# A change to a kernel

A Trainium2 kernel in raw Bass. Each change is traced through the code before it is run; then its result is given, and at the end why.

## The inputs

From the reference program:

~~~python
D_MODEL = 1024
BATCH = 1
SEQ = 1024
DEPTH = 1
DEC_BATCH = 8
DEC_SEQ = 1
PAST_LEN = 8192
PAGE_SIZE = 128
MIX_WIDTH = D_MODEL
SSM_WIDTH = MIX_WIDTH // 2
CONV_WIDTH = MIX_WIDTH - SSM_WIDTH
SSM_GROUP = 16
N_SSM_GROUPS = SSM_WIDTH // SSM_GROUP
SSM_STATE = 64
CONV_K = 3
CONV_HEADS = 8
D_FF = 2816
IN_PROJ_WIDTH = SSM_WIDTH + 3 * CONV_WIDTH
EPS = 1e-6
DT_MIN = 1e-3
DT_MAX = 1e-1
kernel_name = "hymba_s5_shortconv_macaron_step"
~~~

The reference program's inputs, by name, type and shape:

~~~text
x_prompt: float32 [1, 1024, 1024]
x_sample: float32 [8, 1, 1024]
state_ssm_re: float32 [1, 8, 32, 64]
state_ssm_im: float32 [1, 8, 32, 64]
state_conv: float32 [1, 8, 2, 512]
ffn1_norm: float32 [1, 1024]
ffn1_w_gate: float32 [1, 1024, 2816]
ffn1_w_up: float32 [1, 1024, 2816]
ffn1_w_down: float32 [1, 2816, 1024]
mix_norm: float32 [1, 1024]
w_in: float32 [1, 1024, 2048]
ssm_lambda_re: float32 [1, 32, 64]
ssm_lambda_im: float32 [1, 32, 64]
ssm_log_dt: float32 [1, 32]
ssm_b_re: float32 [1, 32, 64, 16]
ssm_b_im: float32 [1, 32, 64, 16]
ssm_c_re: float32 [1, 32, 16, 64]
ssm_c_im: float32 [1, 32, 16, 64]
ssm_d: float32 [1, 512]
ssm_w_glu: float32 [1, 512, 512]
ssm_b_glu: float32 [1, 512]
conv_w: float32 [1, 3, 512]
w_out: float32 [1, 1024, 1024]
ffn2_norm: float32 [1, 1024]
ffn2_w_gate: float32 [1, 1024, 2816]
ffn2_w_up: float32 [1, 1024, 2816]
ffn2_w_down: float32 [1, 2816, 1024]
final_norm: float32 [1024]
~~~

## The kernel

This version passes the check below. Parts that the changes do not touch are left out, as marked.

~~~python
from contextlib import ExitStack
import numpy as np
import concourse.bass as bass
from concourse import mybir
F32 = mybir.dt.float32
F32R = mybir.dt.float32r
ALU = mybir.AluOpType
ACT = mybir.ActivationFunctionType
P = 128
D = 1024
DC = D // P
SEQ = 1024
DEC = 8
S8 = 8
NK = SEQ // S8
NT = SEQ + DEC
TB = 3
TW = NT // TB
QW = TW // 4
XN = TB * DC
FF = 2816
NF = FF // P
W = 512
WC = W // P
G = 32
GP = G // 2
C16 = 16
NS = 64
EPS = 1e-6
UC = DEC + NK + DEC
XC = DEC + 1 + NK + DEC
YC = DEC + NK
# ... lines 33 to 37 left out
class Unit:
    def __init__(self, slot, before):
        self.slot, self.before = slot, before
    def full(self, bank):
        return 3 * self.before + bank + 1
    def at(self, step):
        return Unit(self.slot, self.before + step)
def plan():
    units, used, weights, loaded = {}, [0, 0], {}, [0, 0, 0]
    def weigh(name, slot, times=1):
        weights[name] = (slot, loaded[slot])
        loaded[slot] += times
    def add(name, slot, weighted=False, times=1, weights_in=None):
# ... lines 51 to 58 left out
    for j, slot in enumerate((2, 1, 0, 1)):
# ... lines 60 to 91 left out
UNITS, WEIGHTS = plan()
# ... lines 93 to 99 left out
DOWN1, DOWNC, DOWNS, DOWN2 = 0, NF, NF + WC, NF + 2 * WC
# ... lines 101 to 104 left out
    return WEIGHTS[special[d]] if isinstance(d, int) and d in special else (2, d)
# ... lines 106 to 108 left out
def hybrid_trunk(nc, a, o):
    ctx = ExitStack()
    def sb(name, shape, dt=F32, stack=ctx):
        return stack.enter_context(nc.sbuf_tensor(name, shape, dt))
    def sem(name):
        return ctx.enter_context(nc.semaphore(name))
    def dram(name, shape):
        return nc.dram_tensor(name, shape, F32, kind="Internal").ap()
    with ctx:
# ... lines 118 to 137 left out
        DT = sb("DT", [32, GP])
        DM = sb("DM", [32, C16])
        st = ExitStack()
# ... lines 141 to 147 left out
        st = ExitStack()
        PROD = sb("PROD", [P, 2, GP, C16], F32, st)
        st.close()
        CARR = sb("CARR", [P, 2, P], F32, st)
        CBUF = sb("CBUF", [16, W], F32, st)
        st.close()
        R = sb("R", [P, NT])
        V = R
        st = ExitStack()
# ... lines 157 to 169 stand in the diff
        ZL = sb("ZL", [P, WC, NT], F32R, st)
        st.close()
        XH = sb("XH", [P, DC, NT], F32R)
        XL = sb("XL", [P, DC, NT], F32R)
        st = ExitStack()
        X = sb("X", [P, S8, D], F32, st)
        st.close()
        CA = sb("CA", [P, GP, 2, 9 * C16], F32, st)
        BD = sb("BD", [P, GP, 2, 2 * C16], F32, st)
        st2 = ExitStack()
        CL = sb("CL", [P, 2, 4, P], F32, st2)
        st2.close()
        BS = sb("BS", [P, GP, 2, P], F32, st)
        st.close()
# ... lines 184 to 190 stand in the diff
        VPRE = sb("VPRE", [P, 2, NK], F32, st)
        DNEW = sb("DNEW", [P, 2, P], F32, st)
        st.close()
# ... lines 194 to 196 left out
        st.close()
# ... lines 198 to 200 left out
        AB = [[ctx.enter_context(nc.psum_tensor(f"bank{s}{b}", [P, 512], F32)) for b in range(3)] for s in range(2)]
# ... lines 202 to 204 left out
        CAD = dram("ca_scratch", [P, GP * 2, 9 * C16])
        T0D = dram("t0_scratch", [P, GP, 2, P])
        banks_full = [sem("banks_full_0"), sem("banks_full_1")]
        banks_free = [sem("banks_free_0"), sem("banks_free_1")]
        raw_full = [sem(f"raw_full_{s}") for s in range(3)]
        w_hi = [sem(f"w_hi_{s}") for s in range(3)]
        w_split = [sem(f"w_split_{s}") for s in range(3)]
# ... lines 212 to 216 left out
        x_in = [sem(f"x_in_{s}") for s in range(S8 + 1)]
# ... lines 218 to 227 left out
        xn_low = [sem("xn_low_pool"), sem("xn_low_dve")]
# ... lines 229 to 252 left out
        kt_done = sem("kt_done")
        dt_k = sem("dt_k")
        t0_out = sem("t0_out")
        u_out = [sem(f"u_out_{j}") for j in range(WC)]
        u_zero = sem("u_zero")
        u_in = sem("u_in")
        carr_in = sem("carr_in")
        cbt_done = sem("cbt_done")
# ... lines 261 to 267 stand in the diff
        z_hi = sem("z_hi")
        z_ready = sem("z_ready")
# ... lines 270 to 275 left out
        def cols(tb):
            return slice(tb * TW, (tb + 1) * TW)
        def ring(i):
            return (S, T)[i % 6 // 3][:, (i % 3) * TW:(i % 3 + 1) * TW]
        def x_bank(s):
            if s < 6:
# ... lines 282 to 292 stand in the diff
        def take(eng, unit, bank=0):
            if isinstance(unit.before, int) and 3 * unit.before + bank == 0:
                return
            eng.wait_ge(banks_free[unit.slot], 3 * unit.before + bank)
        def last_tile(d):
            return TILES * (d + 1)
        x_rows = a["x_prompt"].rearrange("b (k s) d -> (b k) s d", s=S8)
        xs_rows = a["x_sample"].rearrange("b t d -> (b t) d")
        w_in = a["w_in"][0]
        def columns(w, n, k=DC):
# ... lines 303 to 313 left out
        def _(sp):
            def load(slot, n, src):
                if not (isinstance(n, int) and n == 0):
                    sp.wait_ge(w_split[slot], n)
# ... lines 318 to 330 left out
            sp.dma_start(XD[:, :], xs_rows).then_inc(x_in[S8], 16)
# ... lines 332 to 349 left out
            def store_u(j):
                unit = UNITS[("u", j)]
                sp.wait_ge(banks_free[unit.slot], unit.full(2))
                sp.dma_start(UD[j * P:(j + 1) * P, :], (S, T)[j % 2][:, :]).then_inc(u_out[j], 16)
            load_named(("u", 2))
            load(2, DOWNC, down_rows(a["w_out"][0], WC))
# ... lines 356 to 358 left out
            store_u(1)
            load_named(("gc", 0))
# ... lines 361 to 371 stand in the diff
            ug = UD.rearrange("(g c) n -> c g n", c=C16)
            for s in range(S8):
                sp.dma_start(U[s * C16:(s + 1) * C16, :, DEC:DEC + NK], ug[:, :, s * NK:(s + 1) * NK]).then_inc(u_in, 16)
# ... lines 375 to 395 stand in the diff
                sp.wait_ge(banks_free[unit.slot], unit.full(2))
                zg = ZD[j * P:(j + 1) * P, :].rearrange("(g c) n -> c g n", c=C16)
                for t in range(S8):
                    sp.dma_start(zg[:, :, t * NK:(t + 1) * NK],
                                 Z[t * C16:(t + 1) * C16, j % 2, :, DEC:YC]).then_inc(z_out[j], 16)
                with nc.allow_non_contiguous_dma(reason="32 bytes a row, small"):
                    sp.dma_start(zg[:, :, SEQ:NT], Z[0:C16, j % 2, :, 0:DEC]).then_inc(z_out[j], 16)
            unit = UNITS["states"]
            sp.wait_ge(banks_full[unit.slot], unit.full(2))
# ... lines 405 to 412 left out
            sp.dma_start(o["conv_sample"][0, :, 1, :], VO[0:DEC, :]).then_inc(small_out, 16)
            sp.dma_start(o["conv_prompt"][0, 0], VO[DEC:DEC + 2, :]).then_inc(small_out, 16)
# ... lines 415 to 425 left out
            for s in range(S8 + 1):
# ... lines 427 to 429 left out
                else:
                    sp.dma_start(o["y_sample"].rearrange("b t d -> (b t) d"), OUT[0:DEC, s % 2, :]).then_inc(y_out[s % 2], 16)
# ... lines 432 to 434 left out
        def _(pe):
# ... lines 436 to 439 left out
            def bank_wait(unit, b):
                if isinstance(unit.before, int) and unit.before == 0:
                    return
                pe.wait_ge(banks_free[unit.slot], 3 * unit.before + b - 2)
# ... lines 444 to 454 left out
            def down_start(d):
                slot, n = down_weights(d)
                pe.wait_ge(w_split[slot], n + 1)
            def down_block(d, par, tb):
                pe.wait_ge(h_ready, 3 * d + tb + 1)
                for j in range(DC):
                    down_tile(d, par, tb, j)
            def project(unit, weight, xh=XH, xl=XL, k=DC, x_wait=None, down=None):
                slot, number = weight
                pe.wait_ge(w_split[slot], number + 1)
                if down is not None:
                    down_start(down[0])
                for tb in range(TB):
# ... lines 468 to 472 left out
                    out = AB[unit.slot][tb][:, 0:TW]
                    for c in range(k):
                        m = slice(c * P, (c + 1) * P)
                        last = product3(out, WH[:, slot, m], WL[:, slot, m], xh[:, c, cols(tb)],
                                        xl[:, c, cols(tb)], c == 0, c == k - 1)
                        if c == k - 1:
                            last.then_inc(banks_full[unit.slot], 1)
# ... lines 480 to 491 stand in the diff
                                pe.wait_ge(*low_count(k, DC * tb + c))
                            for n in group:
                                slot = weights[n][0]
                                last = product3(AB[units[n].slot][tb][:, 0:TW], WH[:, slot, m], WL[:, slot, m],
# ... lines 496 to 503 stand in the diff
                for q in range(4):
                    at = tb * TW + q * QW
                    last = pe.matmul(AB[1][tb][0:QW, TW + q:TW + q + 1], R[:, at:at + QW], ONES[:, 0:1],
                                     start=True, stop=True)
                last.then_inc(sums_done, 1)
            def norm_spread(k, tb):
                for q in range(4):
                    at = tb * TW + q * QW
                    pe.wait_ge(diag_done, 4 * (TB * (k - 1) + tb) + q + 1)
                    last = pe.matmul(AB[1][tb][:, q * QW:(q + 1) * QW], ONES[0:QW, :], R[0:QW, at:at + QW],
                                     start=True, stop=True)
                last.then_inc(spread_full, 1)
            def last_down(d, free, k):
                down_start(d)
                for tb in range(TB):
                    pe.wait_ge(h_ready, 3 * d + tb + 1)
                    for j in range(DC):
# ... lines 521 to 529 stand in the diff
                if between is not None:
                    between()
                def step(f, par):
                    project(ug.at(f), (0, f + GATE[which]))
                    project(uu.at(f), (1, f + UP[which]), down=(f + (down - 1), par))
                step(1, 0)
                step(2, 1)
                with pe.Fori(1, (NF - 2) // 2) as i:
                    step(i * 2 + 1, 0)
                    step(i * 2 + 2, 1)
                step(NF - 1, 0)
# ... lines 541 to 553 left out
            def x_spread(s):
                m = P if s < S8 else DEC
                bank, earlier = x_bank(s)
                if earlier is not None:
                    pe.wait_ge(spread_free, earlier + 1)
                pe.wait_ge(diag_x, s + 1)
                pe.matmul(bank[:, 0:m], ONES[0:m, :], R[0:m, s * P:s * P + m], start=True, stop=True
                          ).then_inc(spread_full, 1)
            def x_next(transposes, spreads):
                for s in transposes:
                    x_transpose(s)
                for s in spreads:
                    x_spread(s)
            def parameters():
                pe.wait_ge(par_set, 3)
                pe.wait_ge(xt_free, 2 * (S8 + 1))
# ... lines 570 to 574 left out
                    for q in range(4):
                        last = pe.transpose(DB[1 - ri][:, q * P:(q + 1) * P], CL[:, ri, q, :], IDENT[:, :])
                    last.then_inc(par_full, 1)
# ... lines 578 to 586 stand in the diff
                project(UNITS[("u", j)], WEIGHTS[("u", j)])
            pe.wait_ge(disc_p, 4)
            for n in range(8):
# ... lines 590 to 594 left out
                last.then_inc(banks_full[unit.slot], 1)
            for n in range(8, 12):
# ... lines 597 to 603 left out
                last.then_inc(banks_full[unit.slot], 1)
# ... lines 605 to 609 left out
            last.then_inc(banks_full[unit.slot], 3)
# ... lines 611 to 615 left out
            last.then_inc(banks_full[unit.slot], 3)
            for c in range(WC):
# ... lines 618 to 620 left out
                if c == 0:
                    pe.wait_ge(u_in, 16 * 10)
                    for n, items in enumerate(V_BANKS):
                        unit, b = UNITS[("v", n // 3)], n % 3
                        bank_wait(unit, b)
                        for q, i in enumerate(items):
                            ri, g = divmod(i, GP)
                            for g2 in range(2):
                                half = slice(g2 * NS, (g2 + 1) * NS)
# ... lines 630 to 647 stand in the diff
            for ri in range(2):
                pe.transpose(AB[unit.slot][0][:, ri * P:(ri + 1) * P], DNEW[:, ri, :], IDENT[:, :])
                last = pe.transpose(AB[unit.slot][0][0:GP, (2 + ri) * P:(3 + ri) * P],
                                    XS[:, ri * GP:(ri + 1) * GP, DEC + NK], IDENT[:, :])
            last.then_inc(banks_full[unit.slot], 3)
            unit = UNITS["vout"]
            bank_wait(unit, 2)
            pe.wait_ge(conv_step, 10 * WC)
# ... lines 656 to 664 stand in the diff
                project(UNITS[("glu", j)], WEIGHTS[("glu", j)], ZH, ZL, WC, x_wait=zw if j == 0 else None)
                if j >= 1:
                    down_start(DOWNS + j - 1)
                    for tb in range(TB):
                        down_block(DOWNS + j - 1, (j - 1) % 2, tb)
            after = last_down(DOWNS + 3, UNITS[("glu", 3)], 2)
            ffn("2", DOWN2, 2, after, None)
# ... lines 672 to 675 left out
            for s in range(S8 + 1):
# ... lines 677 to 684 left out
                last.then_inc(banks_full[unit.slot], 3)
        @block.scalar
        def _(act):
            def split_hi(slot, n, k=DC, unit=None, down=None):
                act.wait_ge(raw_full[slot], (n + 1) * 16)
                if unit is not None:
                    act.wait_ge(banks_full[unit.slot], unit.full(2))
                if down is not None:
                    act.wait_ge(down_full, last_tile(down))
                act.activation(WH[:, slot, 0:k * P], RAW[:, slot, 0:k * P], ACT.Copy).then_inc(w_hi[slot], 1)
            def h_hi(d, par, tb, wait):
# ... lines 696 to 698 left out
                act.activation(HH[:, par, cols(tb)], T[:, cols(tb)], ACT.Copy).then_inc(hi_done, 1)
            def upper(k, i):
                tb, c = divmod(i, DC)
                act.wait_ge(xn_tmp, XN * k + i + 1)
                act.activation(XH[:, c, cols(tb)], ring(i), ACT.Copy).then_inc(xn_hi, 1)
            def spread(n, columns, src):
                act.wait_ge(spread_full, n + 1)
                act.activation(R[:, columns], src, ACT.Copy).then_inc(spread_free, 1)
            def norm(k, d, free_unit):
                def squares(tb, first, last):
                    for c in range(first, last):
                        i = DC * tb + c
                        act.wait_ge(down_free, TILES * d + DC * tb + c + 1)
                        if i >= 3:
                            block, q = divmod(i - 3, DC)
                            act.wait_ge(acc_done, (DC - 1) * (TB * (k - 1) + block) + max(q, 1))
                        act.activation(SQ[:, (i % 3) * TW:(i % 3 + 1) * TW], HT[:, c, cols(tb)], ACT.Square
                                       ).then_inc(sq_done, 1)
                def root(tb):
                    n = TB * (k - 1) + tb
                    act.wait_ge(sums_done, n + 1)
                    act.activation(RQ[:, n, :], AB[1][tb][0:QW, TW:TW + 4], ACT.Sqrt, bias=EPSC[0:QW, :],
                                   scale=1.0 / D).then_inc(rt_done, 1)
                def spread_block(tb):
                    spread(S8 + 1 + TB * (k - 1) + tb, cols(tb), AB[1][tb][:, 0:TW])
                def uppers(first, last):
                    for i in range(first, last):
                        upper(k, i)
                squares(0, 0, DC)
                squares(1, 0, 5)
                root(0)
                squares(1, 5, DC)
                squares(2, 0, 1)
                spread_block(0)
# ... lines 733 to 746 stand in the diff
                def silu(f, blocks=range(TB)):
                    for tb in blocks:
                        act.wait_ge(banks_full[0], ug.at(f).full(tb))
                        if not (isinstance(f, int) and f == 0):
                            act.wait_ge(banks_free[1], uu.at(f - 1).full(tb))
# ... lines 752 to 754 left out
                        act.activation(S[:, cols(tb)], AB[0][tb][:, 0:TW], ACT.Silu).then_inc(banks_free[0], 1)
                def uppers(f, par):
                    for tb in range(TB):
                        h_hi(f + down, par, tb, (banks_free[1], uu.at(f).full(tb)))
# ... lines 759 to 791 left out
            def x_rms(s):
                src, m = (X[:, s, :], P) if s < S8 else (XD[:, :], DEC)
                act.wait_ge(x_in[s], 16)
                if s > 0:
                    act.wait_ge(sq_x, s)
                act.activation(JUNK[0:m, :], src, ACT.Square, accum_out=SS[0:m, s, 0:1]).then_inc(sq_x, 1)
                act.wait_ge(sq_x, s + 1)
                act.activation(RS[0:m, s:s + 1], SS[0:m, s, 0:1], ACT.Sqrt, bias=EPSC[0:m, :], scale=1.0 / D
                               ).then_inc(sqrt_x, 1)
            def x_spread(s):
                m = P if s < S8 else DEC
                spread(s, slice(s * P, s * P + m), x_bank(s)[0][:, 0:m])
            x_rms(0)
# ... lines 805 to 816 stand in the diff
            x_spread(5)
            for i in range(DC, 2 * DC):
                upper(0, i)
            x_rms(7)
            x_rms(8)
            for s in range(6, S8 + 1):
                x_spread(s)
# ... lines 824 to 830 left out
            def evict(unit, tb, dst):
                act.wait_ge(banks_full[unit.slot], unit.full(tb))
                take(act, unit, tb)
                act.activation(dst[:, cols(tb)], AB[unit.slot][tb][:, 0:TW], ACT.Copy).then_inc(banks_free[unit.slot], 1)
            def next_split(name):
                i = WEIGHTED.index(name)
                slot, number = WEIGHTS[name]
# ... lines 838 to 854 left out
            act.wait_ge(down_full, last_tile(DOWN1 + NF - 1))
            for n in range(12):
                unit, b = UNITS[("tab", n // 3)], n % 3
                act.wait_ge(banks_full[unit.slot], unit.full(b))
                take(act, unit, b)
                if n < 8:
                    act.activation(WT[:, 2 * n:2 * n + 2, :, :].rearrange("p g r n -> p (g r n)"), AB[unit.slot][b][:, :],
                                   ACT.Copy).then_inc(banks_free[unit.slot], 1)
                else:
                    if n == 8:
                        act.wait_ge(disc_p, 5)
                    src = AB[unit.slot][b][0:32, :].rearrange("p (g n) -> p g n", n=P)
                    act.activation(KT[:, 4 * (n - 8):4 * (n - 7), 7 * C16:], src, ACT.Copy
                                   ).then_inc(banks_free[unit.slot], 1)
# ... lines 869 to 879 stand in the diff
            act.activation(CBT[:, :, :].rearrange("p j n -> p (j n)"), AB[unit.slot][0][:, 0:64], ACT.Copy
                           ).then_inc(banks_free[unit.slot], 3)
            for c in range(WC):
                names = [("xc", c), ("gc", c), ("gb", c)]
# ... lines 884 to 888 left out
                else:
                    act.wait_ge(banks_free[UNITS[("gc", c - 1)].slot], UNITS[("gc", c - 1)].full(2))
                for tb in range(TB):
                    evict(unit, tb, S)
                next_split(WEIGHTED[i + 2])
# ... lines 894 to 899 stand in the diff
                        take(act, vu, b)
                        src = AB[vu.slot][b][:, 0:len(items) * YC].rearrange("p (q n) -> p q n", n=YC)
                        act.activation(XS[:, items[0]:items[-1] + 1, DEC + 1:XC], src, ACT.Copy
                                       ).then_inc(banks_free[vu.slot], 2 if n == len(V_BANKS) - 1 else 1)
                for tb in range(TB):
                    h_hi(DOWNC + c, c % 2, tb, (banks_free[unit.slot], unit.full(tb)))
# ... lines 906 to 908 left out
            for j in range(WC):
# ... lines 910 to 912 left out
                for b, items in enumerate(Y_BANKS):
                    act.wait_ge(banks_full[unit.slot], unit.full(b))
                    take(act, unit, b)
                    act.activation(Z[:, j % 2, items[0]:items[-1] + 1, :].rearrange("p g n -> p (g n)"),
                                   AB[unit.slot][b][:, 0:len(items) * YC], ACT.Gelu_apprx_tanh
                                   ).then_inc(banks_free[unit.slot], 1)
            unit = UNITS["states"]
            act.wait_ge(banks_full[unit.slot], unit.full(2))
            take(act, unit)
            act.activation(STO[:, 0:2, :].rearrange("p r n -> p (r n)"), AB[unit.slot][0][:, 0:2 * P], ACT.Copy)
            act.activation(STO[0:GP, 2:4, :].rearrange("p r n -> p (r n)"), AB[unit.slot][0][0:GP, 2 * P:4 * P], ACT.Copy
                           ).then_inc(banks_free[unit.slot], 3)
            act.wait_ge(banks_free[unit.slot], unit.full(2))
            act.nop().then_inc(st_out, 1)
            unit = UNITS["vout"]
            act.wait_ge(banks_full[unit.slot], unit.full(2))
            take(act, unit)
            act.activation(VO[:, :], AB[unit.slot][0][0:16, :], ACT.Copy).then_inc(banks_free[unit.slot], 3)
            act.wait_ge(banks_free[unit.slot], unit.full(2))
            act.nop().then_inc(st_out, 1)
            y3 = UNITS[("y", 3)]
            for tb in range(TB):
                for j in range(WC):
# ... lines 936 to 938 left out
                    act.activation(ZH[:, j, cols(tb)], ZT[:, j, cols(tb)], ACT.Copy).then_inc(z_hi, 1)
            split_hi(2, DOWNS, down=DOWNS - 1)
            for j in range(WC):
                unit = UNITS[("glu", j)]
                for tb in range(TB):
                    act.wait_ge(banks_full[unit.slot], unit.full(tb))
# ... lines 945 to 962 left out
            for s in range(S8 + 1):
                unit = UNITS[("out", s)]
                m = NK if s < S8 else DEC
                act.wait_ge(banks_full[unit.slot], unit.full(2))
# ... lines 967 to 975 left out
        def _(dve):
            def f(t):
                return t.bitcast(F32)
            def split_lo(slot, n, k=DC):
                dve.wait_ge(w_hi[slot], n + 1)
                dve.tensor_tensor(WL[:, slot, 0:k * P], RAW[:, slot, 0:k * P], f(WH[:, slot, 0:k * P]), ALU.subtract
                                  ).then_inc(w_split[slot], 1)
# ... lines 983 to 986 left out
            def add_tile(d, tb, j, scale):
                dve.wait_ge(down_full, TILES * d + DC * tb + j + 1)
                ht = HT[:, j, cols(tb)]
                if scale == 1.0:
                    ins = dve.tensor_tensor(ht, DB[(DC * tb + j) % 2][:, 0:TW], ht, ALU.add)
                else:
                    ins = dve.scalar_tensor_tensor(ht, DB[(DC * tb + j) % 2][:, 0:TW], scale, ht, ALU.mult, ALU.add)
# ... lines 994 to 1003 left out
            def lower(k, i):
                tb, c = divmod(i, DC)
# ... lines 1006 to 1018 stand in the diff
                    dve.reciprocal(RQ[:, n, :], RQ[:, n, :]).then_inc(rcp_done, 1)
                    dve.wait_ge(rcp_done, n + 1)
                    for q in range(4):
                        at = tb * TW + q * QW
                        dve.tensor_scalar(R[0:QW, at:at + QW], IDENT[0:QW, 0:QW], RQ[:, n, q:q + 1], None, ALU.mult
                                          ).then_inc(diag_done, 1)
# ... lines 1025 to 1036 stand in the diff
                ug, uu = UNITS["gate" + which], UNITS["up" + which]
                wg, wu = GATE[which], UP[which]
                def mul(n, tb):
                    if isinstance(n, int) and n == 0:
                        take(dve, uu, tb)
                    dve.wait_ge(banks_full[1], uu.at(n).full(tb))
                    dve.wait_ge(banks_free[0], ug.at(n).full(tb))
# ... lines 1044 to 1047 left out
                    dve.tensor_tensor(T[:, cols(tb)], AB[1][tb][:, 0:TW], S[:, cols(tb)], ALU.mult
                                      ).then_inc(banks_free[1], 1)
# ... lines 1050 to 1086 left out
            def parameters():
# ... lines 1088 to 1092 left out
                dve.nop().then_inc(par_free, 1)
                for ri in range(2):
                    dve.wait_ge(par_full, 2 + ri)
                    for g2 in range(2):
                        half = slice(g2 * NS, (g2 + 1) * NS)
                        src = DB[1 - ri][half, :].rearrange("p (g e c) -> p g e c", e=2, c=C16)[:, :, g2, :]
                        dve.tensor_scalar(CA[half, :, ri, 0:C16], src, (1.0, -1.0)[ri], None, ALU.mult).then_inc(c_done, 1)
                    dve.wait_ge(c_done, 2 * ri + 2)
                    dve.nop().then_inc(par_free, 1)
            dve.wait_ge(const_done, 3)
            def x_tile(s):
                for h in range(2):
                    dve.wait_ge(xt_full, 2 * s + h + 1)
                    m = P if s < S8 else DEC
                    dve.tensor_copy(HT[:, 4 * h:4 * h + 4, s * P:s * P + m],
                                    DB[h][:, 0:4 * m].rearrange("p (c n) -> p c n", n=m)).then_inc(xt_free, 1)
                dve.wait_ge(sqrt_x, s + 1)
                dve.reciprocal(RS[0:m, s:s + 1], RS[0:m, s:s + 1]).then_inc(rcp_x, 1)
                dve.wait_ge(rcp_x, s + 1)
                dve.tensor_scalar(R[0:m, s * P:s * P + m], IDENT[0:m, 0:m], RS[0:m, s:s + 1], None, ALU.mult
                                  ).then_inc(diag_x, 1)
            def x_scaled(tb, last_tile):
                if tb == 0:
                    dve.wait_ge(gain_in, 48)
                dve.wait_ge(spread_free, last_tile + 1)
                dve.wait_ge(xt_free, 2 * last_tile + 2)
                normalised(0, tb)
# ... lines 1120 to 1129 stand in the diff
            x_tile(7)
# ... lines 1131 to 1139 stand in the diff
                next_lo(WEIGHTED[j + 2])
                if j == 0:
# ... lines 1142 to 1154 stand in the diff
                steps[0] += 1
                ins.then_inc(conv_step, 1)
                dve.wait_ge(conv_step, steps[0])
            def taps(k):
                return CW[:, k, c:c + 1]
            for c in range(WC):
                i = WEIGHTED.index(("xc", c))
                xu, gu, bu = UNITS[("xc", c)], UNITS[("gc", c)], UNITS[("gb", c)]
                if c == 0:
                    dve.wait_ge(banks_full[vb.slot], vb.full(2))
                for tb in range(TB):
                    if c > 0:
                        add_block(DOWNC + c - 1, tb, 1.0)
                    dve.wait_ge(banks_full[gu.slot], gu.full(tb))
                    dve.wait_ge(banks_free[xu.slot], xu.full(tb))
                    if c > 0:
                        dve.wait_ge(h_ready, 3 * (DOWNC + c - 1) + 3)
                    take(dve, gu, tb)
                    dve.tensor_tensor(V[:, cols(tb)], AB[gu.slot][tb][:, 0:TW], S[:, cols(tb)], ALU.mult
                                      ).then_inc(banks_free[gu.slot], 1)
# ... lines 1175 to 1177 left out
                dve.wait_ge(banks_free[gu.slot], gu.full(2))
                if c == 0:
                    dve.wait_ge(u_out[3], 16)
                    dve.wait_ge(banks_free[vb.slot], vb.full(2))
                    dve.wait_ge(xs_zero, 1)
# ... lines 1183 to 1197 left out
                for tb in range(TB):
                    dve.wait_ge(banks_full[bu.slot], bu.full(tb))
# ... lines 1200 to 1257 left out
        def _(pool):
            count = [0]
            def chain(ins):
                count[0] += 1
                ins.then_inc(pool_step, 1)
                pool.wait_ge(pool_step, count[0])
# ... lines 1264 to 1277 left out
            def lower(k, first, last):
                for i in range(first, last):
                    if by_dve(i):
                        continue
                    tb, c = divmod(i, DC)
                    pool.wait_ge(xn_hi, XN * k + i + 1)
                    pool.tensor_tensor(XL[:, c, cols(tb)], ring(i), XH[:, c, cols(tb)].bitcast(F32), ALU.subtract
                                       ).then_inc(xn_low[0], 1)
                pool.wait_ge(*low_count(k, last - 1 if not by_dve(last - 1) else last - 2))
            def norm(k):
                for tb in range(TB):
                    for c in range(1, DC):
                        i, n = DC * tb + c, TB * (k - 1) + tb
                        pool.wait_ge(sq_done, XN * (k - 1) + i + 1)
                        square = lambda j: SQ[:, (j % 3) * TW:(j % 3 + 1) * TW]
                        if c == 1:
                            ins = pool.tensor_tensor(R[:, cols(tb)], square(i - 1), square(i), ALU.add)
                        else:
                            pool.wait_ge(acc_done, (DC - 1) * n + c - 1)
                            ins = pool.tensor_tensor(R[:, cols(tb)], R[:, cols(tb)], square(i), ALU.add)
                        ins.then_inc(acc_done, 1)
                lower(k, 0, XN)
# ... lines 1300 to 1390 left out
            pool.dma_start(CAD, CA[:, :, :, :].rearrange("p g r n -> p (g r) n")).then_inc(ca_out, 16)
# ... lines 1392 to 1414 left out
            pool.nop().then_inc(disc_p, 2)
            norm(1)
            tab = UNITS[("tab", 2)]
            pool.wait_ge(banks_full[tab.slot], tab.full(1))
            pool.wait_ge(ca_out, 16)
            chain(pool.memset(KT[:, :, 0:7 * C16], 0.0))
# ... lines 1421 to 1433 stand in the diff
            pool.wait_ge(banks_free[v2.slot], v2.full(2))
            main = XS[:, :, DEC + 1:DEC + 1 + NK].rearrange("p g (b i) -> p g b i", i=8)
            def power(i, what, n, both):
                x = (AP8[:, i, what, :] if i >= 0 else t({0: 12, 1: 13, 2: 11}[what]))
                x = x.rearrange("p (r g o) -> p r g o", r=1, o=1)
                return x.broadcast_to([P, 2, GP, n]) if both else x[:, 0].broadcast_to([P, GP, n])
# ... lines 1440 to 1456 left out
            advance(XS[:, :, XC - DEC:XC], XS[:, :, 0:DEC], -1, DEC)
            for ri in range(2):
# ... lines 1459 to 1470 stand in the diff
         ("conv_prompt", (1, 1, 2, W)), ("re_sample", (1, DEC, G, NS)), ("im_sample", (1, DEC, G, NS)),
         ("conv_sample", (1, DEC, 2, W))]
def kernel(**inputs):
# ... lines 1474 to 1477 left out
    for name, value in inputs.items():
        arrays["in_" + name] = np.ascontiguousarray(value)
        ins[name] = nc.dram_tensor("in_" + name, arrays["in_" + name].shape, F32, kind="ExternalInput").ap()
# ... lines 1481 to 1485 left out
~~~

## The check

Each version is built for the chip and then run in the instruction-level simulator with its race detector on. The run must end, and the outputs must be finite and agree with the reference within bounds. A version can fail by a data race, a semaphore race, a deadlock, NaN or inf, wrong values, a read of memory that it has not written, or a refusal by the build. The simulator fills memory that was never written with NaN and refuses most reads of bytes that still belong to an earlier tile. The race detector takes semaphore waits and drains, with what follows from them, as order. Queue order serves between TensorE's matmuls and transposes, except in the row-tile case below; on another engine it does not order a compute instruction's write after an earlier compute instruction's read, whatever the distance. It also counts as data races, when nothing orders them, two engines on one PSUM bank and 32-partition quadrant, reads included; two matmuls from different row tiles of one tiling mode into one bank and quadrant; and two Pool instructions in which different Q7 cores both read or both write the same 16 partitions, the cores being counted from each operand's start partition. A wait on an engine's compute instruction covers its earlier compute instructions. Most reads of SBUF or PSUM bytes last written under another tensor's name are refused, padding included.

## Change 1, to the kernel above

~~~diff
--- before.py
+++ after.py
@@ -157,13 +157,15 @@
         BRAW = sb("BRAW", [P, 2, GP, C16], F32, st)
         PAR = sb("PAR", [96, P], F32, st)
         st.close()
+        CS = sb("CS", [P, 2, P], F32, st)
+        st.close()
         ST1 = sb("ST1", [P, 2, GP, GP], F32, st)
         ST2 = sb("ST2", [P, 2, GP, GP], F32, st)
         st.close()
         SQ = sb("SQ", [P, NT])
         st = ExitStack()
         T0 = sb("T0", [P, GP, 2, P], F32, st)
-        CB = sb("CB", [P, GP, 2, 2, P], F32, st)
+        CB = sb("CB", [P, GP, 2, P], F32, st)
         Z = sb("Z", [P, 2, 8, YC], F32, st)
         st.close()
         ZH = sb("ZH", [P, WC, NT], F32R, st)
@@ -184,7 +186,7 @@
         sb("over_CA", [P, GP, 2, 9 * C16], F32, st)
         sb("over_BD", [P, GP, 2, 2 * C16], F32, st)
         KT = sb("KT", [32, GP, 15 * C16], F32, st)
-        DTM = sb("DTM", [32, C16], F32, st)
+        DTM = sb("DTM", [32, GP, C16], F32, st)
         st.close()
         U = sb("U", [P, G, UC], F32, st)
         XS = sb("XS", [P, 2 * GP, XC], F32, st)
@@ -261,7 +263,6 @@
         xs_zero = sem("xs_zero")
         scanned = sem("scanned")
         conv_step = sem("conv_step")
-        cb_zero = sem("cb_zero")
         y_tab = [sem(f"y_tab_{j}") for j in range(WC)]
         z_out = [sem(f"z_out_{j}") for j in range(WC)]
         zt_in = [sem(f"zt_in_{j}") for j in range(WC)]
@@ -282,11 +283,13 @@
                 return AB[1][1 + s % 2], s - 2 if s >= 2 else None
             return AB[1][2], s - 1
         def by_dve(i):
-            return i % 3 == 2
+            return i < 3 or i % 3 == 2
+        vector_blocks = sum(map(by_dve, range(XN)))
         def low_count(k, i):
+            mine = sum(map(by_dve, range(i + 1)))
             if by_dve(i):
-                return xn_low[1], XN // 3 * k + (i + 1) // 3
-            return xn_low[0], XN // 3 * 2 * k + (i + 1) - (i + 1) // 3
+                return xn_low[1], vector_blocks * k + mine
+            return xn_low[0], (XN - vector_blocks) * k + i + 1 - mine
         def wait_xn(eng, k):
             eng.wait_ge(*low_count(k, XN - 2))
             eng.wait_ge(*low_count(k, XN - 1))
@@ -361,11 +364,6 @@
             store_u(2)
             load_named(("gb", 0))
             store_u(3)
-            sp.wait_ge(dt_k, 2)
-            for s in range(S8):
-                for g2 in range(2):
-                    sp.dma_start(T0D[s * C16:(s + 1) * C16, :, g2, :],
-                                 KT[g2 * C16:(g2 + 1) * C16, :, (7 - s) * C16:(7 - s) * C16 + P]).then_inc(t0_out, 16)
             for j in range(WC):
                 sp.wait_ge(u_out[j], 16)
             sp.wait_ge(u_zero, 1)
@@ -375,21 +373,25 @@
             with nc.allow_non_contiguous_dma(reason="32 bytes a row, small"):
                 sp.dma_start(U[0:C16, :, 0:DEC], ug[:, :, SEQ:NT]).then_inc(u_in, 16)
                 sp.dma_start(U[P - C16:P, :, DEC + NK:UC], ug[:, :, SEQ:NT]).then_inc(u_in, 16)
+            sp.wait_ge(dt_k, 1)
+            for s in range(S8):
+                for g2 in range(2):
+                    sp.dma_start(T0D[s * C16:(s + 1) * C16, :, g2, :],
+                                 KT[g2 * C16:(g2 + 1) * C16, :, (7 - s) * C16:(7 - s) * C16 + P]).then_inc(t0_out, 16)
             for c in range(1, WC):
                 for what in ("xc", "gc", "gb"):
                     load_named((what, c))
                 load(2, DOWNC + c, down_rows(a["w_out"][0], WC + c))
             load_named(("glu", 0))
-            sp.wait_ge(cb_zero, 1)
+            last = UNITS[("gb", 3)]
+            sp.wait_ge(banks_full[last.slot], last.full(2))
             sp.wait_ge(t0_out, 16 * 16)
             sp.wait_ge(ca_out, 16)
             for j in range(WC):
                 q = slice(4 * j, 4 * j + 4)
                 sp.dma_start(T0[:, q], T0D[:, q]).then_inc(y_tab[j], 16)
-                for g2 in range(2):
-                    half = slice(g2 * NS, (g2 + 1) * NS)
-                    sp.dma_start(CB[half, q, :, g2, :].rearrange("p g r n -> p (g r) n"),
-                                 CAD[half, 8 * j:8 * j + 8, C16:]).then_inc(y_tab[j], 16)
+                sp.dma_start(CB[:, q].rearrange("p g r n -> p (g r) n"), CAD[:, 8 * j:8 * j + 8, C16:]
+                             ).then_inc(y_tab[j], 16)
             load_named(("glu", 1))
             for j in range(WC):
                 unit = UNITS[("y", j)]
@@ -480,12 +482,14 @@
                         if down is not None:
                             down_tile(down[0], down[1], tb, c)
             def project_two(units, weights, k, after):
-                for slot, number in weights:
-                    pe.wait_ge(w_split[slot], number + 1)
                 for tb in range(TB):
                     for unit in units:
                         bank_wait(unit, tb)
-                    for group in (((0, 1),) if tb < TB - 1 else ((0,), (1,))):
+                    for group in (((0, 1),) if k > 0 and tb < TB - 1 else ((0,), (1,))):
+                        if tb == 0:
+                            for n in group:
+                                slot, number = weights[n]
+                                pe.wait_ge(w_split[slot], number + 1)
                         for c in range(DC):
                             m = slice(c * P, (c + 1) * P)
                             if group[0] == 0:
@@ -496,8 +500,8 @@
                                                 XH[:, c, cols(tb)], XL[:, c, cols(tb)], c == 0, c == DC - 1)
                                 if c == DC - 1:
                                     last.then_inc(banks_full[units[n].slot], 1)
-                            if (tb, c) in after:
-                                after[tb, c]()
+                            if (tb, group[-1], c) in after:
+                                after[tb, group[-1], c]()
             def norm_sums(free, k, tb):
                 pe.wait_ge(banks_free[free.slot], free.full(tb))
                 pe.wait_ge(acc_done, (DC - 1) * (TB * (k - 1) + tb + 1))
@@ -521,9 +525,10 @@
                         down_tile(d, d % 2, tb, j)
                         if tb > 0 and j == 4:
                             norm_sums(free, k, tb - 1)
-                        if tb > 0 and j == DC - 1:
-                            norm_spread(k, tb - 1)
-                return {(0, 3): lambda: norm_sums(free, k, TB - 1), (1, 0): lambda: norm_spread(k, TB - 1)}
+                        if tb == 1 and j == DC - 1:
+                            norm_spread(k, 0)
+                return {(0, 1, 2): lambda: norm_spread(k, 1), (0, 1, 5): lambda: norm_sums(free, k, 2),
+                        (1, 1, 1): lambda: norm_spread(k, 2)}
             def ffn(which, down, k, after, between):
                 ug, uu = UNITS["gate" + which], UNITS["up" + which]
                 project_two((ug, uu), (WEIGHTS["gate" + which], FIRST_UP[which]), k, after)
@@ -578,9 +583,8 @@
             x_next((0, 1), (0,))
             x_next((2,), (1,))
             x_next((3,), (2,))
-            x_next((4,), (3,))
-            ffn("1", DOWN1, 0, {(0, DC - 1): lambda: x_next((5, 6), (4, 5)), (1, DC - 1): lambda: x_next((7, 8), (6, 7, 8))},
-                parameters)
+            ffn("1", DOWN1, 0, {(0, 0, DC - 1): lambda: x_next((4,), (3,)), (0, 1, DC - 1): lambda: x_next((5, 6), (4, 5)),
+                                (1, 0, DC - 1): lambda: x_next((7, 8), (6, 7, 8))}, parameters)
             after = last_down(DOWN1 + NF - 1, UNITS["up1"].at(NF - 1), 1)
             project_two((UNITS[("u", 0)], UNITS[("u", 1)]), (WEIGHTS[("u", 0)], WEIGHTS[("u", 1)]), 1, after)
             for j in range(2, WC):
@@ -630,18 +634,22 @@
                                 last = pe.matmul(AB[unit.slot][b][half, q * YC:(q + 1) * YC], WT[:, g, ri, half],
                                                  U[:, 2 * g + g2, DEC:UC], start=True, stop=True)
                         last.then_inc(banks_full[unit.slot], 2 if n == len(V_BANKS) - 1 else 1)
+            d = DOWNC + 3
+            down_start(d)
+            down_block(d, d % 2, 0)
             pe.wait_ge(scanned, 1)
             for j in range(WC):
                 unit = UNITS[("y", j)]
-                pe.wait_ge(y_tab[j], 48)
+                pe.wait_ge(y_tab[j], 32)
                 for b, items in enumerate(Y_BANKS):
                     bank_wait(unit, b)
                     for q, i in enumerate(items):
                         g = 8 * j + i
                         out = AB[unit.slot][b][:, q * YC:(q + 1) * YC]
                         pe.matmul(out, T0[:, g // 2, g % 2, :], U[:, g, 0:YC], start=True, stop=False)
-                        pe.matmul(out, CB[:, g // 2, 0, g % 2, :], XS[:, g // 2, 0:YC], start=False, stop=False)
-                        last = pe.matmul(out, CB[:, g // 2, 1, g % 2, :], XS[:, GP + g // 2, 0:YC], start=False, stop=True)
+                        half = slice(g % 2 * NS, (g % 2 + 1) * NS)
+                        pe.matmul(out, CB[half, g // 2, 0, :], XS[half, g // 2, 0:YC], start=False, stop=False)
+                        last = pe.matmul(out, CB[half, g // 2, 1, :], XS[half, GP + g // 2, 0:YC], start=False, stop=True)
                     last.then_inc(banks_full[unit.slot], 1)
             unit = UNITS["states"]
             bank_wait(unit, 2)
@@ -656,9 +664,7 @@
             for j in range(WC):
                 last = pe.transpose(AB[unit.slot][0][0:16, j * P:(j + 1) * P], VOUT[:, j, :], IDENT[:, :])
             last.then_inc(banks_full[unit.slot], 3)
-            d = DOWNC + 3
-            down_start(d)
-            for tb in range(TB):
+            for tb in range(1, TB):
                 down_block(d, d % 2, tb)
             zw = [(z_ready, 4), (z_ready, 8), (z_ready, 12)]
             for j in range(WC):
@@ -733,14 +739,15 @@
                 squares(2, 1, 5)
                 root(1)
                 squares(2, 5, DC)
-                spread_block(1)
                 for u in free_unit:
                     act.wait_ge(banks_full[u.slot], u.full(2))
-                uppers(0, 6)
+                uppers(0, 4)
+                spread_block(1)
+                uppers(4, DC)
                 root(2)
-                uppers(6, DC + 3)
+                uppers(DC, DC + 4)
                 spread_block(2)
-                uppers(DC + 3, XN)
+                uppers(DC + 4, XN)
             def ffn(which, down):
                 ug, uu = UNITS["gate" + which], UNITS["up" + which]
                 wg, wu = GATE[which], UP[which]
@@ -805,12 +812,14 @@
             x_rms(1)
             x_spread(0)
             split_hi(0, 0)
-            for s in range(2, 5):
+            for s in range(2, 4):
                 x_rms(s)
                 x_spread(s - 1)
-            split_hi(1, 0)
             for i in range(DC):
                 upper(0, i)
+            x_rms(4)
+            x_spread(3)
+            split_hi(1, 0)
             x_rms(5)
             x_rms(6)
             x_spread(4)
@@ -869,11 +878,8 @@
             unit = UNITS["carried"]
             act.wait_ge(banks_full[unit.slot], unit.full(2))
             take(act, unit)
-            act.wait_ge(xs_zero, 1)
-            for ri in range(2):
-                last = act.activation(XS[:, ri * GP:(ri + 1) * GP, 0:DEC].rearrange("p g t -> p t g"),
-                                      AB[unit.slot][0][:, ri * P:(ri + 1) * P].rearrange("p (t g) -> p t g", g=GP), ACT.Copy)
-            last.then_inc(banks_free[unit.slot], 3)
+            act.activation(CS[:, :, :].rearrange("p r n -> p (r n)"), AB[unit.slot][0][:, 0:2 * P], ACT.Copy
+                           ).then_inc(banks_free[unit.slot], 3)
             unit = UNITS["buffer"]
             act.wait_ge(banks_full[unit.slot], unit.full(2))
             take(act, unit)
@@ -894,6 +900,7 @@
                 next_split(WEIGHTED[i + 3])
                 unit = UNITS[("gb", c)]
                 if c == 0:
+                    act.wait_ge(xs_zero, 1)
                     for n, items in enumerate(V_BANKS):
                         vu, b = UNITS[("v", n // 3)], n % 3
                         act.wait_ge(banks_full[vu.slot], vu.full(b))
@@ -1006,13 +1013,15 @@
                 dve.wait_ge(xn_hi, XN * k + i + 1)
                 dve.tensor_tensor(XL[:, c, cols(tb)], ring(i), f(XH[:, c, cols(tb)]), ALU.subtract
                                   ).then_inc(xn_low[1], 1)
-            def normalised(k, tb):
-                for i in range(DC * tb, DC * (tb + 1) + 2):
+            def normalised(k, tb, after={}):
+                for i in range(DC * tb, DC * (tb + 1) + 1):
                     if i < DC * (tb + 1):
                         scaled(k, i)
-                    if i - 2 >= DC * tb and by_dve(i - 2):
-                        lower(k, i - 2)
-            def norm(k, d, scale):
+                    if i > DC * tb and by_dve(i - 1):
+                        lower(k, i - 1)
+                    if i in after:
+                        after[i]()
+            def norm(k, d, scale, splits=()):
                 def diagonals(tb):
                     n = TB * (k - 1) + tb
                     dve.wait_ge(rt_done, n + 1)
@@ -1025,12 +1034,15 @@
                 for tb in range(TB):
                     for j in range(DC):
                         add_tile(d, tb, j, scale)
-                        if tb > 0 and j == 5:
-                            diagonals(tb - 1)
+                        if tb == 1 and j == 5:
+                            diagonals(0)
+                    if tb == 0:
+                        for name in splits:
+                            split_lo(*WEIGHTS[name])
                 dve.wait_ge(h_ready, 3 * d + 3)
                 for tb in range(TB):
                     dve.wait_ge(spread_free, S8 + 1 + TB * (k - 1) + tb + 1)
-                    normalised(k, tb)
+                    normalised(k, tb, {3: lambda: diagonals(1)} if tb == 0 else {})
                     if tb == 0:
                         diagonals(2)
             def ffn(which, down):
@@ -1120,10 +1132,11 @@
             x_tile(0)
             x_tile(1)
             split_lo(0, 0)
-            for s in range(2, 5):
+            for s in range(2, 4):
                 x_tile(s)
+            x_scaled(0, 2)
+            x_tile(4)
             split_lo(1, 0)
-            x_scaled(0, 2)
             x_tile(5)
             x_tile(6)
             x_scaled(1, 5)
@@ -1131,9 +1144,7 @@
             x_tile(8)
             x_scaled(2, 8)
             ffn("1", DOWN1)
-            split_lo(*WEIGHTS[("u", 0)])
-            split_lo(*WEIGHTS[("u", 1)])
-            norm(1, DOWN1 + NF - 1, 0.5)
+            norm(1, DOWN1 + NF - 1, 0.5, [("u", 0), ("u", 1)])
             def next_lo(name):
                 split_lo(*WEIGHTS[name], WC if name[0] == "glu" else DC)
             for j in range(WC):
@@ -1142,13 +1153,12 @@
                     split_lo(2, DOWNC)
             unit = UNITS[("tab", 3)]
             dve.wait_ge(banks_free[unit.slot], unit.full(2))
-            for g in range(GP):
-                dve.tensor_scalar(DTM[:, :], DM[:, :], DT[:, g:g + 1], None, ALU.mult).then_inc(kt_done, 1)
-                dve.wait_ge(kt_done, 2 * g + 1)
-                dve.tensor_tensor(KT[:, g, 7 * C16:8 * C16], KT[:, g, 7 * C16:8 * C16], DTM[:, :], ALU.add
-                                  ).then_inc(kt_done, 1)
-                dve.wait_ge(kt_done, 2 * g + 2)
-            dve.nop().then_inc(dt_k, 2)
+            dve.tensor_tensor(DTM[:, :, :], DM[:, :].rearrange("p (o c) -> p o c", o=1).broadcast_to([32, GP, C16]),
+                              DT[:, :].rearrange("p (g o) -> p g o", o=1).broadcast_to([32, GP, C16]), ALU.mult
+                              ).then_inc(kt_done, 1)
+            dve.wait_ge(kt_done, 1)
+            skip = KT[:, :, 7 * C16:8 * C16]
+            dve.tensor_tensor(skip, skip, DTM[:, :, :], ALU.add).then_inc(dt_k, 1)
             vb = UNITS["buffer"]
             steps = [0]
             def step_done(ins):
@@ -1421,13 +1431,18 @@
             pool.nop().then_inc(disc_p, 1)
             tab = UNITS[("tab", 3)]
             pool.wait_ge(banks_full[tab.slot], tab.full(2))
+            pool.memset(U[:, :, 0:DEC], 0.0)
+            chain(pool.memset(U[:, :, DEC + NK:UC], 0.0))
+            pool.nop().then_inc(u_zero, 1)
             pool.wait_ge(t0_out, 16 * 16)
             pool.memset(XS[:, :, DEC:DEC + 1], 0.0)
             chain(pool.memset(VPRE[:, :, 0:1], 0.0))
+            carried = UNITS["carried"]
+            pool.wait_ge(banks_free[carried.slot], carried.full(2))
+            for ri in range(2):
+                chain(pool.tensor_copy(XS[:, ri * GP:(ri + 1) * GP, 0:DEC],
+                                       CS[:, ri, :].rearrange("p (t g) -> p g t", g=GP)))
             pool.nop().then_inc(xs_zero, 1)
-            pool.memset(U[:, :, 0:DEC], 0.0)
-            chain(pool.memset(U[:, :, DEC + NK:UC], 0.0))
-            pool.nop().then_inc(u_zero, 1)
             v3 = UNITS[("v", 3)]
             pool.wait_ge(banks_free[v3.slot], v3.full(2))
             v2 = UNITS[("v", 2)]
@@ -1459,12 +1474,6 @@
                 chain(pool.tensor_copy(DNEW[:, ri, :].rearrange("p (t g) -> p g t", g=GP),
                                        XS[:, ri * GP:(ri + 1) * GP, XC - DEC:XC]))
             pool.nop().then_inc(scanned, 1)
-            last = UNITS[("gb", 3)]
-            pool.wait_ge(banks_full[last.slot], last.full(2))
-            for g2 in range(2):
-                half = slice(g2 * NS, (g2 + 1) * NS)
-                chain(pool.memset(CB[half, :, :, 1 - g2, :], 0.0))
-            pool.nop().then_inc(cb_zero, 1)
             pool.wait_ge(conv_step, 10 * WC)
             norm(2)
 _OUTS = [("y_prompt", (1, SEQ, D)), ("y_sample", (DEC, 1, D)), ("re_prompt", (1, 1, G, NS)), ("im_prompt", (1, 1, G, NS)),
~~~

### Trace

1. The hunks in order.
 - Allocation: new `CS` [P,2,P]; `CB` halved to [P,GP,2,P]; `DTM` grown to [32,GP,C16]; semaphore `cb_zero` removed.
 - `by_dve`/`low_count`: blocks 0 and 1 move to DVE; `vector_blocks` is introduced.
 - SP: the T0D stores go after the U loads, `dt_k` is awaited at 1, and the CB load is one DMA per j after gb3.
 - PE: `project_two` groups and keys, `last_down`, `x_next` placement, `down_block(DOWNC+3, 0)` before y, and y matmuls on 64-partition halves.
 - ACT: norm order, x prologue, carried evict into CS, `xs_zero` wait moved.
 - DVE: `normalised` lag 1, `diagonals(1)` inside it, splits after block 0, prologue order, DTM in two ops.
 - Pool: U memsets earlier, CS copied to XS, CB memset removed.

2. Overlay of U, XS, KT and DTM, in bytes from the stack base. over_CA is 18432 and over_BD 4096, so KT runs 22528–37888 (15360 bytes) and DTM 37888–38912. U is 32·144·4 = 18432, exactly over_CA. XS runs 18432–36992, VPRE to 38016, DNEW to 39040. Does the earlier U fill hit KT before T0D is stored? U ends at 18432 and KT begins at 22528, so no. U does cover CA. Pool has already executed `pool.wait_ge(ca_out, 16)` and then waits for tab 3's `banks_full`, which follows the PE table reads. SP's U loads wait `u_zero`. Closed.

3. XS and VPRE overlap KT, and DNEW now overlaps DTM. Pool's first XS write follows `pool.wait_ge(t0_out, 16 * 16)`. Those 16 stores wait `dt_k` ≥ 1, which the final KT add raises after waiting for the DTM multiply. So both DTM accesses and all KT reads precede XS, VPRE and DNEW. The DTM operands have shape [32,16,16], all in SBUF from partition 0.

4. CS sits where BRAW, ST1 and SQ begin (SQ is 4128 bytes, CS 1024). Could ACT's write meet Pool's reads of SQ from norm 1? ACT's `root` waits `sums_done`, PE's sums wait `acc_done` through the last accumulation, and ACT evicts carried later. Pool reads CS after `carried.full(2)` is free, and `chain` waits each copy. Views: XS [P,16,8] against CS "p (t g) -> p g t" with g=16, t=8, which agree. XS columns 0–7 come from Pool, 8 from the memset, 9–144 from ACT. ACT waits `xs_zero` before its V evict. Every column is written under XS before PE reads it.

5. CB, T0 and Z now pack tighter: T0 0–16384, CB to 32768, Z 32768–41472. XH is 0–33024 and XL follows. ZL is 16512–33024, so its last 256 bytes newly overlap `Z[:,0,0,0:64]`. Those bytes are ZL block j=3, columns 968–1031, written in the last tb pass. ACT's conversion loop has j inside tb, so ZT[2], loaded through ZD from the j=2 `z_out` stores, was consumed before. The lines that write ZL are left out, but a low part needs ZH of its block. T0 and CB loads wait gb3's `full(2)`, after the last projection reading XH and XL. Z is written only after y matmuls, which wait those loads. `y_tab` gets 16 + 16 = 32, the awaited value.

6. The y matmuls. Without zero fill, even g uses partitions 0–63 and odd g 64–127, each against XS of the same half, so the sum is the same: the dropped halves multiplied zeros. Is this a row-tile conflict in one bank? For g=0 the sequence is T0 with K=128, then two matmuls on row tile 0; for g=1, T0 with K=128, then two on row tile 64. All write 128 partitions of one bank. The two row tiles of 64-row mode are never adjacent: a full-array T0 matmul, which uses both halves, stands between them. The check counts pairs across row tiles of one mode; queue order holds from half 0 to T0 and from T0 to half 1, giving a chain. The Trainium skill's PSUM page warns of row tiles writing one bank at the same time, so this stays the riskiest access, though the chain orders it. T0's start flag clears the bank's bits, but the previous column group is complete.

7. Low counts. `by_dve` is true for 0,1,2,5,8,11,14,17,20,23, which is 10; Pool has 14. At i=22 Pool's target is 14k+14, at i=23 DVE's is 10k+10. `normalised` block 0 issues lower 0,1,2,5; block 1 issues 8,11,14; block 2 ends at i=24 with 23. None is lost.

8. Norm deadlock test. DVE adds block 0, splits, adds block 1 with `diagonals(0)` at j=5; ACT's `root(0)` needs squares to tile 12, already added. DVE then adds all of block 2. In `normalised`, i=3 has scaled 3 and lower 2, needing upper 2; ACT runs uppers 0–3 before `spread_block(1)`. `diagonals(1)` needs `root(1)`, which precedes the uppers. PE's key (0,1,2) spreads block 1; key (0,1,5) needs low blocks to 5, and ACT's uppers 4–7 precede `root(2)`. DVE then does `diagonals(2)`. Key (1,1,1) needs blocks 8 and 9; ACT does uppers 8–11 before `spread_block(2)`. No cycle. AB[1][2] is not projected until block 2, whose data needs that spread read.

9. Prologue. PE spreads tiles 0–2, gate block 0 waits its low parts, and DVE's `x_scaled(0, 2)` needs `gain_in` 48, `xt_free` 6, `spread_free` 3 and ACT's uppers 0–5. Then PE transposes 4 and spreads 3; DVE's tile 3 came before. ACT then does rms 4, spread 3, split 1; DVE does tile 4 and split 1; PE waits `w_split[1]` only for group (1,). With k=0, all tb have separate groups, so keys (0,0,7), (0,1,7), (1,0,7) all fire. Up block 1 in AB[1][1] waits low data that follows spread 4's read. Closed.

10. Does `down_block(DOWNC+3, 0)` before y stall? Its 8 tiles use two DB banks, so DVE must add tiles before y starts. The DVE lines for that add are left out, so its place relative to z work cannot be read. SP's y loads wait on gb3, already issued; nothing printed makes those adds depend on y.

11. Weighing: step 10 leaves a possible stall unseen, and step 6's row tiles are separated by full-array matmuls. Aliases, counts and waits close on printed lines. The riskiest access is the half-partition y matmul, closed by the T0 matmul between halves. The forecast is a pass.

Verdict before the run: it passes the check (chance of passing: 66 in 100).

### Result

The version failed with a data race.

~~~text
PsumBankConflict: PSUM bank conflict (core 0): PE WRITE(bank00) and the earlier PE WRITE(bank00) both use PSUM bank 0, partitions 0-31, and nothing orders them: the earlier instruction is PE instruction #6395 and engine PE is only synchronized with PE instructions through #6386. PSUM collision: two Tensor Engine matmuls from different row tiles (stationary operands at SBUF partitions 0 and 64, tiling mode 64x128) write the same PSUM bank quadrant (partitions 0-127 and 0-127) without ordering. The PE array runs different row tiles of one tiling mode concurrently; on trn2 this is NRT error 1004 (PSUM_COLLISION) at 4 or more fp32 columns per matmul and silently wrong sums at 1-2 columns.
Prior Instruction I-3907 :  PE Matmult out=[dt.float32@bank00_set:[[512, 128], [1, 136]]] in=[dt.float32@XS_set+2320:[[4640, 64], [1, 136]], dt.float32@CB_set+128:[[4096, 64], [1, 128]]] start_tensor_calc=False stop_tensor_calc=True tile_size=(64, 128) tile_position=(0, 0) 
Current Instruction I-3909 :  PE Matmult out=[dt.float32@bank00_set+136:[[512, 128], [1, 136]]] in=[dt.float32@XS_set+296960:[[4640, 64], [1, 136]], dt.float32@CB_set+262144:[[4096, 64], [1, 128]]] start_tensor_calc=False stop_tensor_calc=False tile_size=(64, 128) tile_position=(64, 0) 
~~~

## Trying a fix

The earlier write, I-3907, is the second `CB` matmul of g=0: `XS_set+2320` is 16·145 and `CB_set+128` is its second table, on row tile 0. The current write, I-3909, is the first `CB` matmul of g=1: output column 136, `XS_set+296960` = 64·4640, row tile 64. The change's `half` slices set this off. Step 6 relied on I-3908, the full-array `T0` matmul between them, but queue order does not serve across row tiles of one tiling mode in one bank and quadrant, and no wait covers #6395. A repair needs a completion wait between the halves in each bank. Grouping each bank's even groups before its odd ones needs one wait per bank and keeps the halved `CB`. The V matmuls slice only output columns, so they lack this slip.

~~~diff
--- before.py
+++ after.py
@@ -263,4 +263,5 @@
         xs_zero = sem("xs_zero")
         scanned = sem("scanned")
+        y_even = sem("y_even")
         conv_step = sem("conv_step")
         y_tab = [sem(f"y_tab_{j}") for j in range(WC)]
@@ -644,11 +645,17 @@
                 for b, items in enumerate(Y_BANKS):
                     bank_wait(unit, b)
-                    for q, i in enumerate(items):
-                        g = 8 * j + i
-                        out = AB[unit.slot][b][:, q * YC:(q + 1) * YC]
-                        pe.matmul(out, T0[:, g // 2, g % 2, :], U[:, g, 0:YC], start=True, stop=False)
-                        half = slice(g % 2 * NS, (g % 2 + 1) * NS)
-                        pe.matmul(out, CB[half, g // 2, 0, :], XS[half, g // 2, 0:YC], start=False, stop=False)
-                        last = pe.matmul(out, CB[half, g // 2, 1, :], XS[half, GP + g // 2, 0:YC], start=False, stop=True)
+                    for parity in range(2):
+                        half = slice(parity * NS, (parity + 1) * NS)
+                        for q, i in enumerate(items):
+                            if i % 2 != parity:
+                                continue
+                            g = 8 * j + i
+                            out = AB[unit.slot][b][:, q * YC:(q + 1) * YC]
+                            pe.matmul(out, T0[:, g // 2, g % 2, :], U[:, g, 0:YC], start=True, stop=False)
+                            pe.matmul(out, CB[half, g // 2, 0, :], XS[half, g // 2, 0:YC], start=False, stop=False)
+                            last = pe.matmul(out, CB[half, g // 2, 1, :], XS[half, GP + g // 2, 0:YC], start=False, stop=True)
+                        if parity == 0:
+                            last.then_inc(y_even, 1)
+                            pe.wait_ge(y_even, len(Y_BANKS) * j + b + 1)
                     last.then_inc(banks_full[unit.slot], 1)
             unit = UNITS["states"]
~~~

The `y_even` wait covers every row-tile-0 matmul before row tile 64 starts in a bank; reuse of a bank is ordered by `bank_wait`. At 136 columns a bank holds at most three groups, so eight groups in three banks likely put both parities in each, and the counts meet. Columns stay keyed by `q`, and each group finishes before the next clears bits. `y_even` takes the place of `cb_zero`. A later race or wrong value hidden behind this fault is the main remaining risk. Chance of passing: 80 in 100.

The patched version passed the check.

The run confirms that one completion wait between even and odd groups in each bank closes the reported race, and that the counts meet; the patched version was not run on a chip. It cures the fault and keeps the halved `CB`. The try's "A repair needs a completion wait" is too strict: putting the even and odd groups in different banks would also remove the conflict. That each bank holds both parities rested on the left-out `Y_BANKS`. "slice only output columns" is wrong: the V matmuls write output partitions, `[half, q * YC:(q + 1) * YC]`, with all rows contracted.

## Why change 1 failed

The rule that decides comes from the check and the message: queue order does not hold between matmuls from different row tiles of one tiling mode that write one bank and quadrant, and disjoint columns of one bank do not help. Before the change, every y matmul contracted over all 128 partitions, the `CB` ones against a table with a zeroed half, so the y matmuls did not sit on different row tiles.

Chip: the Trainium skill's PSUM page reports error 1004, or silently wrong sums at 1-2 columns, for writes from different row tiles of one tiling mode into one bank and quadrant. Here a full-array matmul is queued between the two, and the failing version was not run on a chip, so harm there is not shown.

The trace in hindsight. Step 6 went wrong. It found the exact pair of row tiles in one bank, then closed it with "queue order holds from half 0 to T0 and from T0 to half 1, giving a chain". Composing an order through an intervening full-array matmul was assumed. The check grants queue order "except in the row-tile case below" and otherwise counts semaphore waits and drains. The loop has `bank_wait` once per bank and nothing between successive g.

"Never adjacent" answered the wrong question: the rule asks for ordering, not adjacency. The step had itself cited the page that warns of row tiles in one bank.

Step 11 repeated the error by saying the access is "closed by the T0 matmul between halves". Its "Aliases, counts and waits close on printed lines" also said too much, since step 5 had noted that the lines that write `ZL` are left out. The possible stall raised in step 10 is in code the patched version keeps, and that version ran to the end.

To carry over. When a change slices a matmul's operands to partition halves to skip zeros, check whether matmuls from different row tiles of one tiling mode (here start partitions 0 and 64) reach one PSUM bank and quadrant with no semaphore wait or drain that orders them; a full-array matmul in the queue between them did not count as order in this check.
